# A change to a kernel

A Trainium2 kernel in raw Bass. Each change is traced through the code before it is run; then its result is given, and at the end why.

## The inputs

From the reference program:

~~~python
D_MODEL = 1024
BATCH = 1
SEQ = 1024
DEPTH = 1
DEC_BATCH = 8
DEC_SEQ = 16
PAST_LEN = 1024
CHUNK = 64
GMLP_CHUNK = 128
GMLP_WIDTH = D_MODEL // 2
GMLP_HEADS = 4
GMLP_HEAD_DIM = GMLP_WIDTH // GMLP_HEADS
SSM_WIDTH = D_MODEL - GMLP_WIDTH
SSM_GROUP = 16
SSM_GROUPS = SSM_WIDTH // SSM_GROUP
SSM_STATE = 64
MIX_WIDTH = GMLP_WIDTH + SSM_WIDTH
IN_WIDTH = 2 * GMLP_WIDTH + SSM_WIDTH
N_EXPERTS = 16
N_EXPERT_GROUPS = 4
EXPERTS_PER_GROUP = N_EXPERTS // N_EXPERT_GROUPS
TOP_K = 2
D_EXPERT = D_MODEL // 2
EPS = 1e-6
DT_MIN = 1e-3
DT_MAX = 1e-1
kernel_name = 'hybrid_gmlp_s5_moe_stream_step'
F32 = jnp.float32
~~~

The reference program's inputs, by name, type and shape:

~~~text
x_prompt: float32 [1, 1024, 1024]
x_sample: float32 [8, 16, 1024]
c_prompt: float32 [1, 1024]
c_sample: float32 [8, 1024]
state_s5_re: float32 [1, 8, 32, 64]
state_s5_im: float32 [1, 8, 32, 64]
w_ada: float32 [1, 1024, 6144]
b_ada: float32 [1, 6144]
g_norm_mix: float32 [1, 1024]
g_norm_ffn: float32 [1, 1024]
w_in: float32 [1, 1024, 1536]
gmlp_v_gain: float32 [1, 512]
gmlp_w_spatial: float32 [1, 4, 128, 128]
gmlp_b_spatial: float32 [1, 4, 128]
s5_a_re: float32 [1, 32, 64]
s5_a_im: float32 [1, 32, 64]
s5_log_dt: float32 [1, 32]
s5_b_re: float32 [1, 32, 64, 16]
s5_b_im: float32 [1, 32, 64, 16]
s5_c_re: float32 [1, 32, 16, 64]
s5_c_im: float32 [1, 32, 16, 64]
s5_d: float32 [1, 32, 16]
s5_w_glu: float32 [1, 512, 512]
s5_b_glu: float32 [1, 512]
w_out: float32 [1, 1024, 1024]
w_router: float32 [1024, 16]
b_router: float32 [16]
w_gate: float32 [1, 16, 1024, 512]
w_up: float32 [1, 16, 1024, 512]
w_down: float32 [1, 16, 512, 1024]
g_final: float32 [1024]
~~~

## The kernel

This version passes the check below. Parts that the changes do not touch are left out, as marked.

~~~python
import math
from contextlib import ExitStack
import concourse.bass as bass
from concourse import mybir
ALU = mybir.AluOpType
ACT = mybir.ActivationFunctionType
AX = mybir.AxisListType
F32 = mybir.dt.float32
I32 = mybir.dt.int32
BF16 = mybir.dt.bfloat16
F32R = mybir.dt.float32r
P = 128
D = 1024
KD = D // P
SEQ, DB, DS = 1024, 8, 16
NT = (SEQ + DB * DS) // P
TP = SEQ // P
# ... lines 18 to 20 left out
GW = D // 2
# ... lines 22 to 28 left out
SB = 2
# ... lines 30 to 53 left out
def hybrid_step(nc, x_prompt, x_sample, c_prompt, c_sample, state_re, state_im, w_ada, b_ada, g_mix, g_ffn,
# ... lines 55 to 58 left out
    with ctx:
# ... lines 60 to 94 left out
        vn = area("RC", 0, NT, GW)
# ... lines 96 to 100 left out
        X1 = area("RE", 0, NT, D)
# ... lines 102 to 113 left out
        junk_h = area("RT", 2048, 512).bitcast(BF16)
# ... lines 115 to 133 left out
        gfb = area("RD", 0, 2, D)
# ... lines 135 to 143 left out
        OUT_REST = area("RB", 3072, D)
# ... lines 145 to 152 left out
        w_hi = [rounded(f"w_hi{n}", "RA", n * SLW, SLW)[:, :] if n < 9 else rounded(f"w_hi{n}", "RG", D + (n - 9) * SLW, SLW)[:, :]
# ... lines 154 to 157 left out
        wv_raw, wv_lo = rounded("wv_raw", "RW", 8192, KD, 512, dt=F32), rounded("wv_lo", "RW", 8192, KD, 512)
        wv_hi = rounded("wv_hi", "RB", 0, KD, 512)
# ... lines 160 to 162 left out
        wo_raw = [rounded(f"wo_raw{h}", "RW", 4096 * (1 + h), KD, 512, dt=F32) for h in range(2)]
        wo_lo = [rounded(f"wo_lo{h}", "RW", 4096 * (1 + h), KD, 512) for h in range(2)]
        wo_hi = [rounded("wo_hi0", "RW", 0, KD, 512), rounded("wo_hi1", "RA", 5120, KD, 512)]
        m_hi = rounded("m_hi", "RD", 0, 2, KD, P)
        u_lo = rounded("u_lo", "RB", 0, KG, TOK)
        b_lo = rounded("b_lo", "RC", 0, KG, TOK)
        WO_PIECES = [(0, 0), (0, 2), (0, 4), (0, 6), (1, 4), (1, 6), (1, 0), (1, 2)]
# ... lines 170 to 175 stand in the diff
        fin = area("RW", 8192, 4, D)
        diag = area("RA", 0, 2, NT, P)
        last_rows, last_rowsT = area("RA", 2304, AHEAD, P), area("RA", 6144, AHEAD, P)
        comb = area("RA", 4096, 2, D)
        gfin = area("RG", 0, D)
# ... lines 181 to 203 left out
        st = sb("st", [P, 6, NT])
# ... lines 205 to 223 left out
        eps = sb("eps", [P, 1])
        b64, total = area("RC", 2560, 32, parts=1), area("RC", 2592, 4, parts=1)
        at_place = area("RT", 0, NT * P).bitcast(BF16).rearrange("p (j n) -> p j n", n=P)
        in_block = area("RG", D, 2 * NT, COLS)
        num = area("RG", 2 * D, 2 * NT * COLS).bitcast(BF16).rearrange("p (r j n) -> p r j n", r=2, n=COLS)
        blk = area("RG", 3 * D, 2 * NT)
        list_f = area("RG", 3 * D + 64, COLS)
        place = area("RG", 3 * D + 128, 2 * NT)
        pos_i, place_i = (area("RG", 3 * D + 256 + 32 * n, 2 * NT).bitcast(I32) for n in range(2))
        of_last = area("RG", 3 * D + 192, 2, 2, AHEAD)
# ... lines 234 to 251 stand in the diff
        def chained(eng, s):
            count = [0]
            def link(ins):
# ... lines 255 to 263 left out
        LDW = [S["ld_w0"], S["ld_w1"], S["ld_w2"], S["ld_w3"]]
        slot_at = [ring[:, 0], ring[:, 1], ring[:, 2], area("RC", 0, KD, 512)]
        LANDINGS = {item: 16 * [i for i in SLOT_OF if SLOT_OF[i] == slot].index(item) + 16 for item, slot in SLOT_OF.items()}
# ... lines 267 to 273 left out
        def turn_bank(item):
            return B[4 + IN_TURN.index(item) % 2]
        def bank_free(eng, item):
            at = IN_TURN.index(item)
# ... lines 278 to 298 left out
        def c_rows(eng, r, c_in):
            for h in range(2):
                for a_in in range(2):
                    src = c_in[0, 16 * h:16 * h + 16].rearrange("(gg a) q p -> a gg q p", a=2)[a_in]
                    eng.dma_start(crow[:, 2 * r + h, SS * a_in:SS * a_in + SS], src).then_inc(S["ld_c"], 16)
        @block.sync
        def _(sp):
            sp.dma_start(rows[0:8, 0], c_prompt.rearrange("a (k p) -> (a k) p", p=P)).then_inc(S["ld_vec"], 16)
            sp.dma_start(rows[8:72, 0], c_sample.rearrange("a (k p) -> (a k) p", p=P)).then_inc(S["ld_vec"], 16)
            sp.dma_start(rows[0:48, 1], b_ada.rearrange("a (k p) -> (a k) p", p=P)).then_inc(S["ld_mlp"], 16)
            sp.dma_start(rows[48:56, 1], g_mix.rearrange("a (k p) -> (a k) p", p=P)).then_inc(S["ld_mlp"], 16)
            sp.dma_start(rows[56:64, 1], g_ffn.rearrange("a (k p) -> (a k) p", p=P)).then_inc(S["ld_mlp"], 16)
            sp.dma_start(rows[64:68, 1], b_glu.rearrange("a (k p) -> (a k) p", p=P)).then_inc(S["ld_mlp"], 16)
# ... lines 312 to 335 left out
            def y_store(s):
                sp.wait_ge(S["y_sb"], s + 1)
                for pos in range(L):
                    sp.dma_start(y_d[64 * s:64 * s + 64, pos].rearrange("(g q) c -> q g c", q=SQ),
                                 U[SQ * pos:SQ * pos + SQ, 4 * s:4 * s + 4]).then_inc(S["y_out" if s < 6 else "y_last"], 16)
            def y_load(j):
                sp.dma_start(yT[:, j], y_d[P * j:P * j + P].rearrange("p s c -> p (s c)")).then_inc(S["y_in" if j < KG - 1 else "y_in_last"], 16)
            for s in range(PR // SB):
                if s < 7:
                    sp.wait_ge(S["ada_used"], 5 + s)
# ... lines 346 to 355 left out
            sp.wait_ge(S["y_last"], 16 * L * 2)
            y_load(KG - 1)
            load("out", 0, wo_raw[0][:, :, :])
            sp.wait_ge(S["ada_used"], 12)
            load("out", 1, wo_raw[1][:, :, :])
            sp.dma_start(X1[:, 0:TP], x_prompt[0].rearrange("(t p) d -> p t d", p=P)).then_inc(S["ld_xres"], 16)
            sp.dma_start(X1[:, TP], xs_rows).then_inc(S["ld_xres"], 16)
# ... lines 363 to 378 left out
            slices(slice(0, 1), None, (*EARLY, *range(EARLY[0])))
            sp.wait_ge(S["wo_ps"], 2 * NT)
            slices(slice(0, 1), None, range(2 * KE, SLOTS))
# ... lines 382 to 387 left out
            block_weights(0, slice(1, 2), TOP)
# ... lines 389 to 393 left out
            block_weights(11, slice(4, 5), BN)
            before_last = sp.value_load(nblk[0:1, 2:3], min_val=NE - 2, max_val=NE + EXTRA - 2)
            last_small = sp.value_load(nblk[0:1, 3:4], min_val=NE - 3, max_val=NE + EXTRA - 3)
            with sp.Fori(NE - 3, before_last) as i:
                block_weights(i - 1, bass.ds(i + 2, 1), XB)
# ... lines 399 to 409 stand in the diff
        def _(gp):
            g = nc.gpsimd
            lk = chained(gp, S["chain_g"])
# ... lines 413 to 416 left out
            g.memset(eps[:, :], EPS).then_inc(S["consts"], 1)
            gp.dma_start(arow[0:PR, 0], a_re[0].rearrange("(g a) p -> g (a p)", a=2)).then_inc(S["ld_s5a"], 16)
            gp.dma_start(arow[0:PR, 1], a_im[0].rearrange("(g a) p -> g (a p)", a=2)).then_inc(S["ld_s5a"], 16)
            gp.dma_start(dtnat[0:PR], log_dt[0].rearrange("(g a) -> g a", a=2)).then_inc(S["ld_s5a"], 16)
            gp.dma_start(dqnat[0:SG], d_skip[0]).then_inc(S["ld_s5a"], 16)
            g.memset(MT, 0.0).then_inc(S["zeroed"], 1)
            for r, (s_in, b_in) in enumerate(((state_re, b_re), (state_im, b_im))):
                gp.dma_start(bnat[:, r], b_in[0].rearrange("(g a) p q -> (a p) g q", a=2)).then_inc(S["ld_s5"], 16)
                gp.dma_start(srow[:, r], s_in[0].rearrange("b (g a) p -> (b g) (a p)", a=2)).then_inc(S["ld_s5"], 16)
# ... lines 426 to 439 left out
            for dst, pattern, base, each in ((tok_low[:, :], [[0, 1]], 0, 1), (tok_high[:, :, :], [[0, 2], [P, NT]], 0, 0)):
                g.iota(dst, pattern=pattern, base=base, channel_multiplier=each, allow_small_or_imprecise_dtypes=True).then_inc(S["zeroed"], 1)
            gp.wait_ge(S["tables"], 1)
            gp.wait_ge(S["tables"], 2)
            for s in range(PR // SB):
                sl = slice(SB * s, SB * s + SB)
# ... lines 446 to 466 left out
            gp.dma_start(wr[:, :, 0:NE], w_router.rearrange("(k p) n -> p k n", p=P)).then_inc(S["ld_wr"], 16)
# ... lines 468 to 479 left out
            for dst, pattern, base in ((firsts, [[P, COLS]], 0), (places, [[1, P]], 0)):
                g.iota(dst, pattern=pattern, base=base, channel_multiplier=0, allow_small_or_imprecise_dtypes=True).then_inc(S["zeroed"], 1)
            lk(g.memset(zf, 0.0))
            gp.dma_start(ys_d[NE * STRIDE:YROWS].rearrange("(p a) (b n) -> p (a b) n", p=64, n=256),
                         zf[0:64].unsqueeze(1).to_broadcast([64, (EXTRA + 1) * XB // 64 * 4, 256])).then_inc(S["ys_zero"], 16)
            main_rows = ys_d[0:NE * STRIDE].rearrange("(b n) (c m) -> n b c m", n=STRIDE, m=256)
            for ranks, n in ((slice(0, 1), BN), (slice(2, WIDE), BN), (slice(WIDE, MIDDLE), MID), (slice(MIDDLE, NE - 1), P)):
                for r in range(ranks.start, ranks.stop):
                    gp.dma_start(main_rows[n:STRIDE, r], zf[0:STRIDE - n].unsqueeze(1).to_broadcast([STRIDE - n, 4, 256])).then_inc(S["ys_zero"], 16)
            for r in (NE - 2, NE - 1):
                gp.dma_start(main_rows[0:P, r], zf[:, :].unsqueeze(1).to_broadcast([P, 4, 256])).then_inc(S["ys_zero"], 16)
# ... lines 491 to 504 left out
            def block_rows(i, at, n):
                gp.wait_ge(S["xt2_ps"], 2 * i)
                gp.sem_inc(S["idx_seen"], 1)
                gp.dma_start(idx[:, 0:2 if n > P else 1], list_d[:, at]).then_inc(S["idx_in"], 16)
                gp.wait_ge(S["idx_in"], 16 * i)
                gp.sem_inc(S["idx_seen"], 1)
# ... lines 511 to 518 left out
            block_rows(12, slice(8, 10), BN)
            with gp.Fori(NE - 3, before_last) as i:
                block_rows(i, bass.ds(i + NE + 2, 1), XB)
            block_rows(before_last, slice(10, 12), BN)
            block_rows(last_block, slice(2 * NE - 4, 2 * NE - 3), XB)
            gp.wait_ge(S["ys_zero"], 16 * 17)
            gp.wait_ge(S["out_d"], 32 * last_block + 16)
            gp.sem_inc(S["idx_seen"], 1)
            gp.wait_ge(S["w_used"], SLOTS * last_block + 4)
            gp.sem_inc(S["idx_seen"], 1)
            def gather_choices(t):
                if t >= 4:
                    gp.wait_ge(S["comb_used"], t - 3)
# ... lines 532 to 537 left out
            gp.sem_inc(S["idx_seen"], 1)
            gather_choices(2)
            gp.wait_ge(S["out_d"], 32 * n_blocks + 16)
# ... lines 541 to 546 stand in the diff
            lk = chained(act, S["chain_s"])
            for n in range(TP // 2):
                act.dma_start(x_pair[n], x_prompt[0].rearrange("(n t p) d -> n p t d", p=P, t=2)[n]).then_inc(S[f"ld_x{n}"], 16)
            act.dma_start(xin[TP], xs_rows).then_inc(S["ld_x4"], 16)
            act.dma_start(wsrow, w_sp[0].rearrange("h i j -> i h j")).then_inc(S["ld_ws"], 16)
            def x_sumsq(t):
                act.wait_ge(S[f"ld_x{t // 2}"], 16)
                lk(a.activation(junk_x, xin[t], ACT.Square, accum_out=st[:, 0, t:t + 1]))
                a.activation(st[:, 1, t:t + 1], st[:, 0, t:t + 1], ACT.Sqrt, scale=1.0 / D, bias=eps[:, 0:1]).then_inc(S["sq_done"], 1)
            def x_columns(t):
                act.wait_ge(S["xt_ps"], t + 1)
                a.copy(hT[:, 4:8, P * t:P * t + P], B[2 * (t % 2) + 1][:, :].rearrange("p (k m) -> p k m", k=4)).then_inc(S["xr_s"], 1)
            def modulation_rows(c):
                act.wait_ge(S["ada_used"], c + 1)
                if c:
                    act.wait_ge(S["ada_ps"], c)
                a.copy(arows, ada_bank(c)[:, :]).then_inc(S["ada_rows"], 1)
            act.wait_ge(S["setup_ps"], 1)
# ... lines 565 to 568 left out
            act.wait_ge(S["setup_ps"], 3)
            a.copy(vecT[:, :], B[6][:, 0:68]).then_inc(S["setup_sb"], 1)
            a.copy(aT[:, :, :], B[7][:, 0:32].rearrange("p (r g) -> p r g", r=2)).then_inc(S["cond_t"], 1)
            a.copy(q[:, 0], B[7][:, 32:48]).then_inc(S["dt_in"], 1)
# ... lines 573 to 576 left out
            act.wait_ge(S["setup_ps"], 4)
            a.copy(h0[:, :, :, :], B[7][:, 128:384].rearrange("p (r b g) -> p r b g", r=2, b=DB)).then_inc(S["cond_t"], 1)
            a.copy(cc, B[6][:, :].rearrange("p (r g q) -> p r g q", r=2, g=PR)).then_inc(S["cond_t"], 1)
            a.copy(dq[:, :], B[7][0:SQ, 48:48 + SG]).then_inc(S["cond_t"], 1)
            act.wait_ge(S["dt_in"], 1)
            a.activation(q[:, 1], q[:, 0], ACT.Exp).then_inc(S["dt_in"], 1)
            modulation_rows(0)
            act.wait_ge(S["mg_in"], 1)
            a.activation(q[:, 4], q[:, 2], ACT.Exp).then_inc(S["dt_in"], 1)
            a.activation(q[:, 5], q[:, 2], ACT.Exp, scale=float(L)).then_inc(S["dt_in"], 1)
            act.wait_ge(S["setup_ps"], 5)
            a.copy(wT[:, :, :], B[2][:, :].rearrange("p (h i) -> p h i", h=GH)).then_inc(S["ws_done"], 1)
            modulation_rows(1)
            modulation_rows(2)
            act.wait_ge(S["mg_in"], 2)
            a.activation(sincos, angle, ACT.Sin).then_inc(S["dt_in"], 1)
            modulation_rows(3)
            act.wait_ge(S["am_done"], 1)
            for at, n in ((0, 384), (384, 384), (768, 256)):
                for k in range(4, KD):
# ... lines 597 to 603 stand in the diff
                a.copy(hm_hi[:, t % 2], hT[:, :, P * t:P * t + P]).then_inc(S["hmh_done"], 1)
            for n in range(12):
                j, tb = divmod(n, 3)
# ... lines 607 to 609 left out
                a.copy(ubT[:, j % 2, :, 48 * tb:48 * tb + 48],
# ... lines 611 to 623 left out
                if n == 6:
                    act.dma_start(brt[:, :], b_router.partition_broadcast(P)).then_inc(S["ld_ws"], 16)
            for n in range(SG // 8):
                act.wait_ge(S["kt_ps"], n + 1)
                for o in range(2):
                    last = a.copy(KT[:, 8 * n + o:8 * n + 8:2], kt_bank(n, o)[0:SQ, :].rearrange("p (g m) -> p g m", g=4))
                last.then_inc(S["kt_sb"], 1)
            act.wait_ge(S["tables"], 3)
            act.dma_start(vgain, v_gain[0].partition_broadcast(P)).then_inc(S["ld_gain"], 16)
            act.dma_start(bsp, b_sp[0].partition_broadcast(P)).then_inc(S["ld_gain"], 16)
            for t in range(NT):
# ... lines 635 to 637 left out
                a.activation(vn[:, t], v_bank(t)[:, :], ACT.Gelu_apprx_tanh).then_inc(S["v_gelu"], 1)
            act.wait_ge(S["stats_v"], NT)
            a.activation(st[:, 2], st[:, 3], ACT.Sqrt, bias=eps[:, 0:1]).then_inc(S["std_v"], 1)
# ... lines 641 to 644 left out
            def g_columns(s):
# ... lines 646 to 648 left out
                a.copy(gt, B[2][:, :].rearrange("p (r g m) -> p r g m", r=2, g=SB)).then_inc(S["g_sb"], 1)
            def y_gelu(s):
                act.wait_ge(S["y_ps"], s + 1)
                for o in range(2):
                    last = a.activation(U[:, 4 * s + o:4 * s + 4:2], B[1 + 2 * o][:, 0:SB * CH].rearrange("p (g c) -> p g c", g=SB),
                                        ACT.Gelu_apprx_tanh)
# ... lines 655 to 661 stand in the diff
            u_gelu(1)
            for s in range(PR // SB):
                for n in U_OF_STEP[s]:
# ... lines 665 to 673 left out
            act.wait_ge(S["setup_ps"], 6)
            a.copy(fsr, B[2][:, :].rearrange("p (r m) -> p r m", r=4)).then_inc(S["setup_sb"], 1)
            act.wait_ge(S["mix_ps"], NT)
            act.wait_ge(S["am_done"], 2)
            def widen(dst, src, first):
                a.copy(dst.rearrange("p (k b s) -> p k b s", k=KD, b=DB),
                       src[:, first:first + KD, 1:NC].unsqueeze(3).to_broadcast([P, KD, DB, DS])).then_inc(S["wide_in"], 1)
            for n, (src, first) in ((1, (Af, 0)), (3, (modT, 24)), (5, (modT, 16))):
                widen(bc[:, n], src, first)
            def wide_rows(n):
                act.wait_ge(S["bc_ps"], n + 1)
                for h in range(2):
                    last = a.copy(bc[:, n, 512 * h:512 * h + 512], B[2 * (n % 2) + h][:, :])
# ... lines 687 to 693 stand in the diff
                src, at = (uT, 0) if part == 0 else (bT, KG)
                a.copy(m_hi[:, t % 2, at:at + KG], src[:, :, P * t:P * t + P]).then_inc(S["mh_done"], 1)
            for n in range(16):
# ... lines 697 to 700 left out
                a.activation(ytm[n % 2], glu_bank(n)[:, 0:288], ACT.Sigmoid, bias=vecT[:, 64 + j:65 + j]).then_inc(S["sig_sb"], 1)
# ... lines 702 to 716 left out
            def h2_columns(t):
                if t >= 2:
                    act.wait_ge(S["lg_ps"], t - 1)
                for h in range(2):
                    act.wait_ge(S["h2t_ps"], 2 * t + h + 1)
                    a.copy(h2T[:, t % 2, 4 * h:4 * h + 4], B[h][:, :].rearrange("p (k m) -> p k m", k=4)).then_inc(S["h2t_sb"], 1)
                act.dma_start(h2_d[P * t:P * t + P], h2r[:, t % 2]).then_inc(S[f"h2_out{t % 2}"], 16)
            def logit_rows(t):
                act.wait_ge(S["lg_ps"], t + 1)
                if t:
                    act.wait_ge(S["lg_done"], t)
                a.copy(lgT, B[2][:, P * (t % 2):P * (t % 2) + P]).then_inc(S["lg_sb"], 1)
            def high_parts(i, *slots):
                for n in slots:
                    act.wait_ge(LDS[n], 16 * i + 16)
                    a.copy(w_hi[n], w_raw[n]).then_inc(S["hi_done"], 1)
            for t in range(NT):
                act.wait_ge(S["x1_done"], t + 1)
                lk(a.activation(junk_h, X1[:, t], ACT.Square, accum_out=st[:, 0, t:t + 1]))
                a.activation(st[:, 1, t:t + 1], st[:, 0, t:t + 1], ACT.Sqrt, scale=1.0 / D, bias=eps[:, 0:1]).then_inc(S["ss_done"], 1)
# ... lines 737 to 750 left out
            act.dma_start(gfin, g_final.partition_broadcast(P)).then_inc(S["ld_gain"], 16)
            act.wait_ge(S["route_dve"], 1)
# ... lines 753 to 780 left out
            def small_block_on_act(i, first_row, following):
# ... lines 782 to 801 left out
                a.copy(OUT[:, 0:512], B[4][:, :]).then_inc(S["out_main"], 2)
                act.wait_ge(S["w_used"], SLOTS * i + SLOTS)
                a.copy(OUT[:, 512:1024], B[5][:, :]).then_inc(S["out_sb"], 1)
# ... lines 805 to 809 left out
            def block_on_act(i, first_row, n, following):
                rest = n - P
                for pair in range(KE // 2):
# ... lines 813 to 818 left out
                    for f in (2 * pair, 2 * pair + 1) if rest < P else ():
                        act.wait_ge(S["he_full"], 2 * (KE * i + f) + 1)
                        a.copy(he_l[:, f, BN:BN + rest], he_h[:, f, P:n]).then_inc(S["he_rest"], 1)
# ... lines 822 to 825 left out
                for m in range(2):
                    act.wait_ge(S["down_ps"], 4 * i + m + 1)
                    a.copy(OUT[:, 512 * m:512 * m + 512], B[4 + m][:, :]).then_inc(S["out_main"], 1)
                for m in range(2):
# ... lines 830 to 835 left out
                    else:
                        last = a.copy(OUT_REST[0:rest, 512 * m:512 * m + 512], B[6 + m][REST:REST + rest, :])
# ... lines 838 to 847 left out
            act.wait_ge(S["ys_zero"], 16 * 17)
# ... lines 849 to 857 left out
            with act.Fori(NE - 3, before_last) as i:
                small_block_on_act(i, XB * i + (NE + 2) * XB, BN)
            block_on_act(before_last, 5 * STRIDE, BN, XB)
# ... lines 861 to 870 stand in the diff
            pe.wait_ge(S["consts"], 1)
            pe.wait_ge(S["ld_vec"], 16 * 2)
            T.transpose(B[5][:, 128:200], rows[0:72, 0], ident[0:72, 0:72]).then_inc(S["setup_ps"], 1)
            def modulation(c):
# ... lines 875 to 880 left out
                last.then_inc(S["ada_used"], 1)
# ... lines 882 to 893 left out
            def x_turned(t):
                pe.wait_ge(S["x_norm"], t + 1)
                if t >= 2:
                    pe.wait_ge(S["xr_v"], t - 1)
                    pe.wait_ge(S["xr_s"], t - 1)
                turned(xin[t], t, 2 * (t % 2)).then_inc(S["xt_ps"], 1)
            pe.wait_ge(S["ld_mlp"], 16 * 4)
            T.transpose(B[6][:, 0:68], rows[0:68, 1], ident[0:68, 0:68]).then_inc(S["setup_ps"], 1)
            pe.wait_ge(S["ld_s5a"], 16 * 4)
            pe.wait_ge(S["dt_wide"], 1)
# ... lines 904 to 906 left out
            T.transpose(B[7][:, 32:48], dtrow[0:PR].rearrange("p a s -> p (a s)"), ident[0:PR, 0:PR]).then_inc(S["setup_ps"], 1)
            for t in range(8):
                x_turned(t)
            pe.wait_ge(S["ld_s5"], 16 * 4)
            pe.wait_ge(S["ld_c"], 16 * 8)
# ... lines 912 to 916 left out
            last.then_inc(S["setup_ps"], 1)
# ... lines 918 to 921 left out
            pe.wait_ge(S["ld_ws"], 16)
            pe.wait_ge(S["xr_v"], 8)
            pe.wait_ge(S["xr_s"], 8)
            for h in range(GH):
                last = T.transpose(B[2][:, P * h:P * h + P], wsrow[:, h], ident[:, :])
            last.then_inc(S["setup_ps"], 1)
# ... lines 928 to 946 left out
            for gp in range(PR):
# ... lines 948 to 950 left out
                for r in range(2):
                    for lo in (0, SS):
                        last = T.matmul(kt_bank(n, lo // SS)[0:SQ, P * (gp % 4):P * (gp % 4) + P], bb[lo:lo + SS, r, gp, :],
# ... lines 954 to 960 stand in the diff
                    pe.wait_ge(S["v_gelu"], t - 3)
                pe.wait_ge(S["hml_done"], t + 1)
                for k in range(KD):
                    o = v_bank(t)[:, :]
                    T.matmul(o, hm_hi[:, t % 2, k], wv_hi[:, k], start=(k == 0), stop=False)
                    T.matmul(o, hm_hi[:, t % 2, k], wv_lo[:, k], start=False, stop=False)
                    last = T.matmul(o, hm_low_of(t)[:, k], wv_hi[:, k], start=False, stop=(k == KD - 1))
# ... lines 968 to 976 left out
            def mix(t):
# ... lines 978 to 982 left out
                if t == TP:
# ... lines 984 to 1049 left out
            def spread(n, src, first, own, banks=0):
                if n >= 2:
                    pe.wait_ge(S["bc_sb"], min(n - 1, 6))
                if n % 2:
                    pe.wait_ge(S["wide_in"], n // 2 + 1)
# ... lines 1055 to 1073 left out
            pe.wait_ge(S["y_in_last"], 16)
# ... lines 1075 to 1093 left out
            def router(t):
                if t == 0:
                    pe.wait_ge(S["ld_wr"], 16)
# ... lines 1097 to 1103 left out
            def logits(t):
                pe.wait_ge(S["lg_sb"], t + 1)
                T.matmul(B[3][:, 256 + NE * t:256 + NE * t + NE], lgT, sel[:, :], start=True, stop=True).then_inc(S["lg_done"], 1)
            for t in range(NT):
                for h in range(2):
                    n = 2 * t + h
# ... lines 1110 to 1116 stand in the diff
                            pe.wait_ge(S["ml_done"], 2 * t + k // KG + 1)
                        m_h, m_l = m_hi[:, t % 2, k], (u_lo if k < KG else b_lo)[:, k % KG, P * t:P * t + P]
                        T.matmul(o, m_h, wo_hi[h][:, k], start=(k == 0), stop=False)
                        T.matmul(o, m_h, wo_lo[h][:, k], start=False, stop=False)
                        last = T.matmul(o, m_l, wo_hi[h][:, k], start=False, stop=(k == KD - 1))
# ... lines 1122 to 1137 left out
            for n in (6, 7):
                spread(n, modT, 40, gfb[:, 1], banks=4)
            spun(6, 0, bc[:, 1, 0:512])
            pe.wait_ge(S["consts"], 3)
            pe.wait_ge(S["route_dve"], 2)
# ... lines 1143 to 1148 left out
            last.then_inc(S["route_pe"], 1)
            pe.wait_ge(S["bc_sb"], 8)
            spun(9, 0, gfb[:, 0, 0:512])
            pe.wait_ge(S["route_dve"], 4)
            pe.wait_ge(S["std_v"], 3)
# ... lines 1154 to 1158 left out
            last.then_inc(S["route_pe"], 1)
# ... lines 1160 to 1194 left out
            def small_block_on_pe(i, following):
# ... lines 1196 to 1224 left out
                for f in range(KE):
# ... lines 1226 to 1228 left out
                    if f == 1 and not more:
# ... lines 1230 to 1232 left out
                        last.then_inc(S["route_pe"], 1)
# ... lines 1234 to 1283 left out
            for t in range(NT):
                pe.wait_ge(S["diag_done"], t + 2)
                pe.wait_ge(S[f"comb_in{t % 4}"], 32 * (t // 4) + 32)
                if t >= 4:
                    pe.wait_ge(S["comb_taken"], t - 3)
                for h in range(2):
# ... lines 1290 to 1295 stand in the diff
                    pe.wait_ge(S["out_sb"], last_block + 2)
                for h in range(2) if t < AHEAD else ():
                    last = T.matmul(B[2 * (t % 4) + h][:, :], last_rows[:, t], OUT[:, 512 * h:512 * h + 512], start=False, stop=True)
                last.then_inc(S["comb_used"], 1)
        @block.vector
        def _(dve):
            v = nc.vector
            lk = chained(dve, S["chain_v"])
            def tt(o, a, b, op):
                return v.tensor_tensor(o, a, b, op)
            def cmul(o, x, y, t):
                lk(tt(t[0], x, y[0], ALU.mult))
                lk(tt(t[1], x, y[1], ALU.mult))
                lk(tt(o[:, 0], t[0][:, 0], t[1][:, 1], ALU.subtract))
# ... lines 1310 to 1314 left out
            def x_normalised(t):
                dve.wait_ge(S["sq_done"], t + 1)
                lk(v.reciprocal(st[:, 4, t:t + 1], st[:, 1, t:t + 1]))
                v.tensor_scalar(xin[t], xin[t], st[:, 4, t:t + 1], None, ALU.mult).then_inc(S["x_norm"], 1)
            def x_columns(t):
                dve.wait_ge(S["xt_ps"], t + 1)
                v.tensor_copy(hT[:, 0:4, P * t:P * t + P], B[2 * (t % 2)][:, :].rearrange("p (k m) -> p k m", k=4)).then_inc(S["xr_v"], 1)
            dve.wait_ge(S["ld_s5a"], 16 * 4)
            v.tensor_copy(dtrow[0:PR], dtnat[0:PR].unsqueeze(2).to_broadcast([PR, 2, SS])).then_inc(S["dt_wide"], 1)
# ... lines 1324 to 1329 left out
            dve.wait_ge(S["dt_in"], 2)
            tt(q[:, 2], aT[:, 0], q[:, 1], ALU.mult).then_inc(S["mg_in"], 1)
# ... lines 1332 to 1356 left out
            v.tensor_scalar(angle, angle, 3.1415925, -3.1415925, ALU.min, ALU.max).then_inc(S["mg_in"], 1)
# ... lines 1358 to 1364 left out
            dve.wait_ge(S["xr_v"], NT)
# ... lines 1366 to 1369 left out
            dve.wait_ge(S["xr_s"], NT)
# ... lines 1371 to 1375 left out
            dve.wait_ge(S["dt_in"], 5)
# ... lines 1377 to 1389 left out
            lk(v.reciprocal(q[:, 14], q[:, 14]))
# ... lines 1391 to 1396 left out
            lk(tt(q[:, 16], q[:, 16], q[:, 17], ALU.subtract))
            lk(tt(q[:, 16], q[:, 16], q[:, 14], ALU.mult))
            dve.wait_ge(S["ld_s5"], 16 * 4)
# ... lines 1400 to 1407 left out
            dve.wait_ge(S["setup_ps"], 5)
            lk(tt(W[:, 0], wtmp, wtmp2, ALU.subtract))
            lk(tt(wtmp, lam[1], cx[0], ALU.mult))
            lk(tt(wtmp2, lam[0], cx[1], ALU.mult))
# ... lines 1412 to 1419 stand in the diff
                    for r in range(2):
                        dve.wait_ge(S[f"ub_out{r}"], 16 * KG // 2)
                tt(hm_low_of(t), hT[:, :, P * t:P * t + P], hm_hi[:, t % 2], ALU.subtract).then_inc(S["hml_done"], 1)
# ... lines 1423 to 1425 left out
            dve.wait_ge(S["ada_used"], 1)
# ... lines 1427 to 1445 left out
            for t in range(NT):
# ... lines 1447 to 1449 left out
                lk(v.bn_stats(bn6[:, t % 2], vn[:, t]))
                lk(v.bn_aggr(mv[:, t], bn6[:, t % 2]))
                v.tensor_copy(st[:, 3, t:t + 1], mv[:, t, 1:2]).then_inc(S["stats_v"], 1)
            dve.wait_ge(S["std_v"], 1)
            dve.wait_ge(S["ld_gain"], 32)
            lk(v.reciprocal(st[:, 5], st[:, 2]))
# ... lines 1456 to 1462 stand in the diff
                dve.wait_ge(S["mix_ps"], t + 1)
                src = turn_bank(("mix", t))[:, :]
                if t < TP:
# ... lines 1466 to 1476 left out
            for s in range(PR // SB):
                sl = slice(SB * s, SB * s + SB)
                Er, Ei = (E[:, r, sl].unsqueeze(1).to_broadcast(both) for r in range(2))
                l8r, l8i = (LP[:, r, sl, L:L + 1].unsqueeze(1).to_broadcast(small_both) for r in range(2))
                hs = h0[:, :, :, sl].rearrange("p r b g -> p r g b")
# ... lines 1482 to 1486 left out
                lk(tt(mid[:, 0], p0[:, 0], p1[:, 1], ALU.subtract))
# ... lines 1488 to 1497 left out
                tt(fs[:, :, 1:NC, sl].rearrange("p r b g -> p r g b"), p0, vin[:, :, :, CP + 1:CH:2], ALU.add).then_inc(S["v5_used"], 1)
                lk(tt(t0[:, 0], t0[:, 0], t1[:, 1], ALU.add))
                lk(tt(t0[:, 1], t0[:, 1], t1[:, 0], ALU.subtract))
# ... lines 1501 to 1509 left out
                lk(tt(h[:, 0, :, 1:CP + 1], t0[:, 0], t1[:, 1], ALU.subtract))
                lk(tt(h[:, 1, :, 1:CP + 1], t0[:, 1], t1[:, 0], ALU.add))
                lk(v.tensor_copy(fs[:, :, 0, sl], h[:, :, :, CP]))
# ... lines 1513 to 1521 left out
                                   op0=ALU.add, op1=ALU.mult).then_inc(S["am_done"], 1)
            for t in (6, 7, 8):
# ... lines 1524 to 1531 stand in the diff
                lo, src, at = (u_lo, uT, 0) if part == 0 else (b_lo, bT, KG)
                tt(lo[:, :, sl], src[:, :, sl], m_hi[:, t % 2, at:at + KG], ALU.subtract).then_inc(S["ml_done"], 1)
# ... lines 1534 to 1551 left out
            for t in range(NT):
                c = 0 if t < TP else 1
                for h in range(2):
                    n = 2 * t + h
                    sl = slice(512 * h, 512 * h + 512)
                    dve.wait_ge(S["wo_ps"], n + 1)
                    tt(wtm[:, h], B[4 + n % 4][:, :], bc[:, 4 + c, sl], ALU.mult).then_inc(S["wo_used"], 1)
# ... lines 1559 to 1568 left out
                for h in range(2):
                    sl = slice(512 * h, 512 * h + 512)
                    lk(v.scalar_tensor_tensor(out=h2r[:, t % 2, sl], in0=X1[:, t, sl], scalar=st[:, 4, t:t + 1], in1=bc[:, c, sl],
                                              op0=ALU.mult, op1=ALU.mult))
                    tt(h2r[:, t % 2, sl], h2r[:, t % 2, sl], bc[:, 2 + c, sl], ALU.add).then_inc(S["h2_rows"], 1)
# ... lines 1574 to 1576 left out
            def low_parts(i, *slots):
                for n in slots:
                    dve.wait_ge(S["hi_done"], SLOTS * i + n + 1)
                    tt(w_lo[n], w_raw[n], w_hi[n], ALU.subtract).then_inc(S["lo_done"], 1)
# ... lines 1581 to 1720 left out
            def small_block_on_dve(i, following):
# ... lines 1722 to 1724 left out
                for pair in range(2):
                    sl = slice(256 * pair, 256 * pair + 256)
# ... lines 1727 to 1737 left out
            def block_on_dve(i, n, following):
                rest = n - P
                for pair in range(KE // 2):
# ... lines 1741 to 1749 left out
                    for f in (2 * pair, 2 * pair + 1):
# ... lines 1751 to 1756 left out
                        tt(he_l[:, f, 0:n], full, he_h[:, f, 0:n], ALU.subtract).then_inc(S["he_done"], 1)
# ... lines 1758 to 1761 left out
                for m in range(2) if rest < P else ():
                    dve.wait_ge(S["rest_sb"], 2 * i + m + 1)
                    sl = slice(512 * m, 512 * m + 512)
# ... lines 1765 to 1767 left out
            def first_low(*slots):
                for n in slots:
                    dve.wait_ge(S["hi_done"], len(EARLY) + n + 1)
                    tt(w_lo[n], w_raw[n], w_hi[n], ALU.subtract).then_inc(S["lo_done"], 1 if n + 1 < EARLY[0] else 1 + len(EARLY))
# ... lines 1772 to 1793 left out
            dve.wait_ge(S["ld_gain"], 48)
            dve.wait_ge(S["bc_sb"], 8)
            def combined(t):
# ... lines 1797 to 1818 stand in the diff
        'w_gate', 'w_up', 'w_down', 'g_final']
_OUTS = [(1, SEQ, D), (DB, DS, D), (1, 1, SG, SS), (1, 1, SG, SS), (1, DB, SG, SS), (1, DB, SG, SS), (1, DB, DS, GW)]
def kernel(**inputs):
# ... lines 1822 to 1836 left out
~~~

## The check

Each version is built for the chip and then run in the instruction-level simulator with its race detector on. The run must end, and the outputs must be finite and agree with the reference within bounds. A version can fail by a data race, a semaphore race, a deadlock, NaN or inf, wrong values, a read of memory that it has not written, or a refusal by the build. The simulator fills memory that was never written with NaN and refuses most reads of bytes that still belong to an earlier tile.

## Change 1, to the kernel above

~~~diff
--- before.py
+++ after.py
@@ -170,6 +170,7 @@
         SLICE_ORDER = [(kind, (pair, kh)) for pair in range(KE // 2) for kind in ("gate", "up") for kh in range(2)] \
             + [("down", f) for f in range(KE)]
         SMALL_ORDER = [(kind, q) for q in range(KD // 2) for kind in ("gate", "up")] + SLICE_ORDER[2 * KE:]
+        POOL_TILES = (3, 5, 7)
         PARTS = ((0, 0), (0, 1), (1, 0))
         EARLY = (5, 6, 7)
         YA = area("RW", 0, 4, 2, D)
@@ -234,18 +235,18 @@
         B = [ctx.enter_context(nc.psum_tensor(f"bank{i}", [P, 512], F32)) for i in range(6)]
         V = ctx.enter_context(nc.psum_tensor("bank67", [P, 2, 512], F32))
         B += [V[:, 0, :], V[:, 1, :]]
-        names = ("ld_wr lg_sb lg_done y_last y_in_last ld_w3 ld_s5a setup_ps ada_used xr_v xr_s ld_x4 vn_mid diag_done comb_taken dt_wide route_dve route_pe ld_ws ys_zero idx_seen wide_in ld_gain ld_vec ld_s5 ld_c ld_mlp ld_x0 ld_x1 ld_x2 ld_x3 ld_w0 "
+        names = ("ld_wr lg_sb lg_done y_last y_in_last ld_w3 ld_s5a setup_ps ada_used xr_v xr_s ld_x4 rows_scaled diag_done comb_taken dt_wide route_dve route_pe ld_ws ys_zero idx_seen wide_in ld_gain ld_vec ld_s5 ld_c ld_mlp ld_x0 ld_x1 ld_x2 ld_x3 ld_w0 "
                  "ld_w1 ld_w2 ld_xres consts zeroed cond_t setup_sb tables kt_ps kt_sb "
                  "mt_placed ada_rows ada_ps ada_sb am_done sq_done x_norm xt_ps ht_sb_v ht_sb_s "
                  "ub_ps ub_sb ub_out0 ub_out1 u_in v_ps v_gelu v_done v_out uu_ps u_sb g_nat g_ps g_sb "
                  "v5_ps v5_used h_done ws_done mix_ps mix_sb y_ps y_sb y_out y_in glu_ps sig_sb b_done bc_ps "
                  "bc_sb wo_ps wo_used x1_done ss_done h2_rows h2_out0 h2_out1 h2t_ps h2t_sb lg_ps "
-                 "wv_hi_done wv_lo_done hmh_done hml_done wo_hi_done wo_lo_done mh_done ml_done "
+                 "hmh_done hml_done w_hi_done w_lo_done mh_done ml_done "
                  "place_done list_sb list_out tab_done idx_in rows_in xt2_ps xt2_sb gate_done "
                  "up_done he_full silu_done he_done w_used hi_done lo_done xh_done down_ps out_sb out_d het_ps "
                  "out_main rest_sb he_rest comb_in0 comb_in1 comb_in2 comb_in3 comb_used fin_ss fin_rs "
                  "fin_done y_done0 y_done1 y_done2 y_done3 fs_out chain_v chain_s chain_g wdiag "
-                 "dt_in mg_in stats_v std_v ").split()
+                 "dt_in mg_in stats_v std_v fin_pool scaled ").split()
         S = {n: sem(n) for n in names}
         LDS = [sem(f"ld_slice{n}") for n in range(SLOTS)]
         block = ctx.enter_context(nc.Block())
@@ -399,11 +400,16 @@
             block_weights(last_small, slice(5, 6), BN)
             block_weights(before_last, slice(NE - 2, NE - 1), XB)
             for t in range(NT):
-                sp.wait_ge(S["fin_done"], t + 1)
-                dst = y_prompt[0].rearrange("(t p) d -> t p d", p=P)[t] if t < TP else y_sample.rearrange("b s d -> (b s) d")
-                sp.dma_start(dst, fin[:, t % 4]).then_inc(S[f"y_done{t % 4}"], 16)
+                if t < TP:
+                    by_pool = t in POOL_TILES
+                    sp.wait_ge(S["fin_pool" if by_pool else "fin_done"], sum((u in POOL_TILES) == by_pool for u in range(t + 1)))
+                    sp.dma_start(y_prompt[0].rearrange("(t p) d -> t p d", p=P)[t], fin[:, t % 4]).then_inc(S[f"y_done{t % 4}"], 16)
+            for h in range(2):
+                sl = slice(512 * h, 512 * h + 512)
+                sp.wait_ge(S["fin_done"], TP - len(POOL_TILES) + h + 1)
+                sp.dma_start(y_sample.rearrange("b s d -> (b s) d")[:, sl], fin[:, TP % 4, sl]).then_inc(S[f"y_done{TP % 4}"], 16)
             for r in range(4):
-                sp.wait_ge(S[f"y_done{r}"], 16 * len(range(r, NT, 4)))
+                sp.wait_ge(S[f"y_done{r}"], 16 * len(range(r, NT, 4)) if r else 16 * 4)
             sp.wait_ge(S["fs_out"], 64)
             sp.wait_ge(S["v_out"], 16)
         @block.gpsimd
@@ -541,6 +547,9 @@
             gp.sem_inc(S["idx_seen"], 1)
             for t in range(AHEAD, NT):
                 gather_choices(t)
+            for t in POOL_TILES:
+                gp.wait_ge(S["rows_scaled"], NT + POOL_TILES.index(t) + 1)
+                g.tensor_tensor(fin[:, t % 4], fin[:, t % 4], gfin, ALU.mult).then_inc(S["fin_pool"], 1)
         @block.scalar
         def _(act):
             a = nc.scalar
@@ -597,7 +606,7 @@
                     last = a.activation(hT[:, k, at:at + n], hT[:, k, at:at + n], ACT.Identity, scale=Am[:, k, 0:1], bias=modT[:, k, 0:1])
                 last.then_inc(S["ht_sb_s"], 1)
             def v_weights_high(k):
-                a.copy(wv_hi[:, k], wv_raw[:, k]).then_inc(S["wv_hi_done"], 1)
+                a.copy(wv_hi[:, k], wv_raw[:, k]).then_inc(S["w_hi_done"], 1)
             def v_columns_high(t):
                 if t >= 2:
                     act.wait_ge(S["v_ps"], t - 1)
@@ -655,7 +664,7 @@
                 last.then_inc(S["y_sb"], 1)
             act.wait_ge(S["stats_v"], NT + 1)
             for t in range(NT):
-                a.activation(vn[:, t], vn[:, t], ACT.Identity, scale=st[:, 5, t:t + 1], bias=st[:, 3, t:t + 1]).then_inc(S["vn_mid"], 1)
+                a.activation(vn[:, t], vn[:, t], ACT.Identity, scale=st[:, 5, t:t + 1], bias=st[:, 3, t:t + 1]).then_inc(S["rows_scaled"], 1)
                 if t == 1:
                     g_columns(0)
             u_gelu(0)
@@ -687,7 +696,7 @@
                 last.then_inc(S["bc_sb"], 1)
             def wo_high(piece):
                 h, k = WO_PIECES[piece]
-                a.copy(wo_hi[h][:, k:k + 2], wo_raw[h][:, k:k + 2]).then_inc(S["wo_hi_done"], 1)
+                a.copy(wo_hi[h][:, k:k + 2], wo_raw[h][:, k:k + 2]).then_inc(S["w_hi_done"], 1)
             def m_high(t, part):
                 if t >= 2 and part == 0:
                     act.wait_ge(S["wo_ps"], 2 * t - 2)
@@ -861,10 +870,24 @@
             small_block_on_act(last_block, LAST_AT, 0)
             for t in range(2, NT):
                 gate_diagonals(t)
-            for t in range(NT):
+            def rows_scaled(t):
+                act.wait_ge(S["scaled"], t + 1)
+                if t >= 4:
+                    act.wait_ge(S[f"y_done{t % 4}"], 16 * (t // 4))
+                a.activation(fin[:, t % 4], X1[:, t], ACT.Copy, scale=st[:, 4, t:t + 1]).then_inc(S["rows_scaled"], 1)
+            for t in range(TP):
                 act.wait_ge(S["fin_ss"], t + 1)
                 lk(a.activation(junk_h, X1[:, t], ACT.Square, accum_out=st[:, 0, t:t + 1]))
                 a.activation(st[:, 1, t:t + 1], st[:, 0, t:t + 1], ACT.Sqrt, scale=1.0 / D, bias=eps[:, 0:1]).then_inc(S["fin_rs"], 1)
+                if t - 1 in POOL_TILES:
+                    rows_scaled(t - 1)
+            act.wait_ge(S["fin_ss"], TP + 1)
+            lk(a.activation(junk_h[:, 0:512], X1[:, TP, 0:512], ACT.Square, accum_out=st[:, 0, TP:NT]))
+            lk(a.activation(st[:, 2, TP:NT], st[:, 0, TP:NT], ACT.Identity, scale=1.0 / D, bias=eps[:, 0:1]))
+            rows_scaled(TP - 1)
+            act.wait_ge(S["fin_ss"], TP + 2)
+            lk(a.activation(junk_h[:, 512:1024], X1[:, TP, 512:1024], ACT.Square, accum_out=st[:, 5, TP:NT]))
+            a.activation(st[:, 1, TP:NT], st[:, 5, TP:NT], ACT.Sqrt, scale=1.0 / D, bias=st[:, 2, TP:NT]).then_inc(S["fin_rs"], 1)
         @block.tensor
         def _(pe):
             T = nc.tensor
@@ -954,7 +977,7 @@
                                         W[lo:lo + SS, r, gp, 0:L, :], start=(r == 0), stop=(r == 1))
                 if gp % 4 == 3:
                     last.then_inc(S["kt_ps"], 1)
-            pe.wait_ge(S["wv_lo_done"], KD)
+            pe.wait_ge(S["w_lo_done"], KD)
             pe.wait_ge(S["kt_sb"], 2)
             for t in range(NT):
                 if t >= 4:
@@ -1110,7 +1133,7 @@
                     if n >= 4:
                         pe.wait_ge(S["wo_used"], n - 3)
                     if t == 0:
-                        pe.wait_ge(S["wo_lo_done"], 4 + 4 * h)
+                        pe.wait_ge(S["w_lo_done"], KD + 4 + 4 * h)
                     o = B[4 + n % 4][:, :]
                     for k in range(KD):
                         if h == 0 and k % KG == 0:
@@ -1290,6 +1313,8 @@
                     for k in range(2):
                         last = T.matmul(B[2 * (t % 4) + h][:, :], diag[:, k, t], YA[:, t % 4, k, 512 * h:512 * h + 512],
                                         start=(k == 0), stop=(k == 1 and t >= AHEAD))
+                    if t == TP and h == 0:
+                        last.then_inc(S["comb_used"], 1)
                 if t == 0:
                     pe.wait_ge(S["out_main"], 2 * last_block + 2)
                     pe.sem_inc(S["idx_seen"], 1)
@@ -1412,8 +1437,8 @@
             v.scalar_tensor_tensor(out=W[:, 1], in0=wtmp, scalar=-1.0, in1=wtmp2, op0=ALU.mult,
                                    op1=ALU.subtract).then_inc(S["tables"], 1)
             for k in range(KD):
-                dve.wait_ge(S["wv_hi_done"], k + 1)
-                tt(wv_lo[:, k], wv_raw[:, k], wv_hi[:, k], ALU.subtract).then_inc(S["wv_lo_done"], 1)
+                dve.wait_ge(S["w_hi_done"], k + 1)
+                tt(wv_lo[:, k], wv_raw[:, k], wv_hi[:, k], ALU.subtract).then_inc(S["w_lo_done"], 1)
             def v_columns_low(t):
                 dve.wait_ge(S["hmh_done"], t + 1)
                 if t == 2:
@@ -1456,7 +1481,7 @@
             v.scalar_tensor_tensor(out=st[:, 3], in0=mv[:, :, 0], scalar=-1.0, in1=st[:, 5], op0=ALU.mult,
                                    op1=ALU.mult).then_inc(S["stats_v"], 1)
             for t in range(NT):
-                dve.wait_ge(S["vn_mid"], t + 1)
+                dve.wait_ge(S["rows_scaled"], t + 1)
                 last = tt(vn[:, t], vn[:, t], vgain, ALU.mult)
             last.then_inc(S["v_done"], 1)
             def mixed(t):
@@ -1524,8 +1549,8 @@
                 mixed(t)
             def wo_low(piece):
                 h, k = WO_PIECES[piece]
-                dve.wait_ge(S["wo_hi_done"], piece + 1)
-                tt(wo_lo[h][:, k:k + 2], wo_raw[h][:, k:k + 2], wo_hi[h][:, k:k + 2], ALU.subtract).then_inc(S["wo_lo_done"], 1)
+                dve.wait_ge(S["w_hi_done"], KD + piece + 1)
+                tt(wo_lo[h][:, k:k + 2], wo_raw[h][:, k:k + 2], wo_hi[h][:, k:k + 2], ALU.subtract).then_inc(S["w_lo_done"], 1)
             def m_low(t, part):
                 dve.wait_ge(S["mh_done"], 2 * t + part + 1)
                 sl = slice(P * t, P * t + P)
@@ -1797,22 +1822,34 @@
                 dve.wait_ge(S["comb_used"], t + 1)
                 for h in range(2):
                     sl = slice(512 * h, 512 * h + 512)
-                    last = tt(comb[:, t % 2, sl], B[2 * (t % 4) + h][:, :], gfb[:, 0 if t < TP else 1, sl], ALU.mult)
+                    last = tt(comb[:, t % 2, sl], B[2 * (t % 4) + h][:, :], gfb[:, 0, sl], ALU.mult)
                 last.then_inc(S["comb_taken"], 1)
                 dve.wait_ge(S["comb_taken"], t + 1)
                 tt(X1[:, t], X1[:, t], comb[:, t % 2], ALU.add).then_inc(S["fin_ss"], 1)
             def finished(t):
                 dve.wait_ge(S["fin_rs"], t + 1)
-                lk(v.reciprocal(st[:, 4, t:t + 1], st[:, 1, t:t + 1]))
+                v.reciprocal(st[:, 4, t:t + 1], st[:, 1, t:t + 1]).then_inc(S["scaled"], 1)
+                if t in POOL_TILES:
+                    return
+                dve.wait_ge(S["scaled"], t + 1)
                 if t >= 4:
                     dve.wait_ge(S[f"y_done{t % 4}"], 16 * (t // 4))
-                v.scalar_tensor_tensor(out=fin[:, t % 4], in0=X1[:, t], scalar=st[:, 4, t:t + 1], in1=gfin,
-                                       op0=ALU.mult, op1=ALU.mult).then_inc(S["fin_done"], 1)
-            for t in range(NT):
+                for sl in (slice(0, D),) if t < TP else (slice(0, 512), slice(512, D)):
+                    v.scalar_tensor_tensor(out=fin[:, t % 4, sl], in0=X1[:, t, sl], scalar=st[:, 4, t:t + 1], in1=gfin[:, sl],
+                                           op0=ALU.mult, op1=ALU.mult).then_inc(S["fin_done"], 1)
+            for t in range(TP):
                 combined(t)
                 if t:
                     finished(t - 1)
-            finished(NT - 1)
+            for h in range(2):
+                sl = slice(512 * h, 512 * h + 512)
+                dve.wait_ge(S["comb_used"], TP + h + 1)
+                tt(comb[:, 0, sl], B[2 * (TP % 4) + h][:, :], gfb[:, 1, sl], ALU.mult).then_inc(S["comb_taken"], 1)
+                dve.wait_ge(S["comb_taken"], TP + h + 1)
+                tt(X1[:, TP, sl], X1[:, TP, sl], comb[:, 0, sl], ALU.add).then_inc(S["fin_ss"], 1)
+                if h == 0:
+                    finished(TP - 1)
+            finished(TP)
 _INS = ['x_prompt', 'x_sample', 'c_prompt', 'c_sample', 'state_s5_re', 'state_s5_im', 'w_ada', 'b_ada', 'g_norm_mix',
         'g_norm_ffn', 'w_in', 'gmlp_v_gain', 'gmlp_w_spatial', 'gmlp_b_spatial', 's5_a_re', 's5_a_im', 's5_log_dt',
         's5_b_re', 's5_b_im', 's5_c_re', 's5_c_im', 's5_d', 's5_w_glu', 's5_b_glu', 'w_out', 'w_router', 'b_router',
~~~

### Trace

1. Hunks in order.
 - `POOL_TILES = (3, 5, 7)` is added.
 - The name list drops `vn_mid`, `wv_hi_done`, `wv_lo_done`, `wo_hi_done`, `wo_lo_done` and gains `rows_scaled`, `w_hi_done`, `w_lo_done`, `fin_pool`, `scaled`.
 - SP stores tiles 0..7 on `fin_pool` or `fin_done`, then y_sample in two halves; the last `y_done0` wait becomes 64.
 - Pool multiplies `fin[:, t % 4]` by `gfin` in place for the three tiles.
 - ACT renames semaphores and adds `rows_scaled(t)`, which writes `fin`; tile 8's sum of squares is split in two, through `st[:, 0]`, `st[:, 2]`, `st[:, 5]`.
 - PE renames its waits and gives an extra `comb_used` after half 0 of tile 8.
 - DVE renames its waits, adds `scaled`, returns early for Pool tiles and splits tile 8 into halves.

2. Semaphore total: five names go and five come, so the number allocated does not change. The 256 of the Trainium skill's overview is approached no closer.

3. `w_hi_done`. ACT's `v_weights_high(k)` gives 1..8 (KD = 8), `wo_high(piece)` then 9..16. DVE waits `k + 1` = 1..8, then `KD + piece + 1` = 9, 12 and 16 for pieces 0, 3 and 7. Could a wo increment satisfy a wv wait? Both are on ACT; its queue is strict FIFO by the Trainium skill's ScalarE facts, and the wv copies precede everything that leads to the wo loads. The increment that reaches a count is therefore fixed. `w_lo_done` comes from DVE alone: PE waits 8, then `KD + 4 + 4 * h` = 12 and 16. These are the old 4 and 8 shifted by 8. The call sites are partly left out, but the old waits demanded eight increments in each group.

4. `rows_scaled`. The vn loop gives 1..9, and DVE waits 1..9 there. Later ACT calls give 10, 11, 12. Pool waits `NT + index + 1` = 10, 11, 12 for tiles 3, 5, 7. ACT's calls come at loop t=4 (tile 3), t=6 (tile 5), and after the loop `rows_scaled(TP - 1)` (tile 7). At t=1, 2, 3, 5 and 7, t-1 is 0, 1, 2, 4, 6, none of them listed. The order and number match.

5. First trips of the tail. DVE: `combined(0)` gives `fin_ss` 1, `combined(1)` gives 2, `finished(0)` waits `fin_rs` 1, the reciprocal gives `scaled` 1 and DVE waits for it before reading `st[:, 4, 0]`. That wait replaces `lk`, so the same-engine read after write that the Trainium skill's VectorE page warns of is covered. The store gives `fin_done` 1.

6. Middle trip, tile 3. DVE runs `combined(4)` (`fin_ss` 5), then `finished(3)` with `fin_rs` 4, giving `scaled` 4, and returns. ACT at t=4 gives `fin_rs` 5, then waits `scaled` 4 and writes `fin[:, 3]`. Does any earlier user of that part of RW remain unordered? ACT follows DVE's `scaled`, so it inherits the order that protected DVE's own writes there, and DVE wrote nothing to slot 3. X1[:, 3] and st[:, 4, 3] come before `scaled` 4. Pool waits `rows_scaled` 10, then writes in place and gives `fin_pool` 1. Does Pool know that `gfin` has landed? DVE waits `ld_gain` 48 before the tail, and the chain DVE, `scaled`, ACT, `rows_scaled`, Pool carries that on. The operands are fp32 in SBUF, all starting on partition 0; Pool touches no PSUM.

7. Slot reuse. Tile 4 on DVE waits `y_done0` 16 (tile 0); tile 5 on ACT waits `y_done1` 16 (tile 1); tile 6 on DVE `y_done2` 16; tile 7 on ACT `y_done3` 16 (tile 3, stored after Pool); tile 8 on DVE `y_done0` 32 (tiles 0 and 4). Each wait requires every increment issued until then, so no partial DMA completion can fill the count.

8. SP counts. Non-Pool tiles 0, 1, 2, 4, 6 wait `fin_done` 1, 2, 3, 4, 5; Pool tiles wait `fin_pool` 1, 2, 3. The halves wait `8 - 3 + h + 1` = 6, 7, and DVE's two stores for tile 8 give 6 and 7. Finally `y_done0` gets 16+16+16+16 = 64, and the others 32 each, as waited.

9. Could the tail deadlock? Pool first issues gathers up to tile 8, which waits `comb_used` 5; PE reaches that at t=4, needing only `comb_taken` 1. After that Pool needs ACT alone. DVE at tile 6 needs tile 2's store. ACT's `rows_scaled(5)` needs tile 1's store and `scaled` 6, which DVE gives in `finished(5)` right after `combined(6)`. ACT's t=6 needs `fin_ss` 7, which is before that. No cycle appears.

10. Last trip. PE at t=8 waits `comb_taken` 5, given by `combined(4)`. Half 0 goes to bank 0 with `comb_used` 9, half 1 to bank 1 with 10; the trailing inc belongs to half 1's last matmul. DVE reads bank 0 while PE writes bank 1: distinct banks. The t < AHEAD additions touch neither, as tile 8 lies in `range(AHEAD, NT)`, which supplies its gather. DVE: half 0 gives `comb_taken` 9, is waited at 9, then `fin_ss` 9; half 1 gives 10 and 10. `comb[:, 0]` was last read by DVE in `combined(6)`, and later waits in `combined(7)` and `finished` lie between.

11. ACT after its loop waits `fin_ss` 9, squares half 0 into st[:, 0, 8] under `lk`, then forms sum/D + eps in st[:, 2, 8] under `lk`. It calls `rows_scaled(7)`, needing `scaled` 8. Is DVE stuck before that? After half 0 DVE runs `finished(7)`, needing `fin_rs` 8, already given by ACT at t=7. DVE then proceeds to half 1 and `fin_ss` 10; ACT squares half 1 into st[:, 5, 8] under `lk` and takes Sqrt(sum2/D + st[:, 2, 8]). That equals the root of the full mean plus eps. `fin_rs` 9 releases `finished(8)`. The old contents of st columns 2 and 5 belong to the v statistics, long finished on the chain to ACT.

12. Does accum_out add to an old value? st[:, 0] is reused in three phases with no clearing in the printed code, so it must overwrite for earlier phases to be right. `ACT.Copy` with a [P, 1] scale: the Trainium skill's ScalarE page gives scale as an immediate or per-partition operand whichever table is read. No bias is passed, so nothing else is needed.

13. Weighing. The riskiest new access is the three-engine use of `fin` slots 3 and 1: ACT writes, Pool rewrites, SP stores. `rows_scaled` 10..12, `fin_pool` 1..3 and the `y_done` waits order all of it. The merged semaphores have one incrementing engine each. The left-out lines leave a small doubt. The forecast is a pass.

Verdict before the run: it passes the check (chance of passing: 88 in 100).

### Result

The version passed the check. It also gave the right result on a Trainium2 chip.

## Why change 1 passed

A near version deadlocked:

~~~text
DeadlockException: Deadlock detected!
simulate(): machine quiescent with 5 timeline(s) still parked — deadlock:
  The program has branches, so an instruction said to be still to come may never run.
  Core 0: SP is stuck at I-946 (EventSemaphore, just after kernel.py:410): y_done1 (Sem230) is 32 and must be >= 48. Everything found on this core that adds to it has run; SP I-933 (DMACopy, kernel.py:406) is the last in program order.
  Core 0: PE is stuck at I-9315 (EventSemaphore, just after kernel.py:1314): barrier_Pool_Activation_PE_DVE_SP_release (Sem97) is 0 and must be >= 1. PL I-9322 (EventSemaphore) would add 4, but comes 1 instruction after I-9321, where PL is stuck.
[cut]
~~~

From that version to this one:

~~~diff
--- before.py
+++ after.py
@@ -410,5 +410,5 @@
                 sp.dma_start(y_sample.rearrange("b s d -> (b s) d")[:, sl], fin[:, TP % 4, sl]).then_inc(S[f"y_done{TP % 4}"], 16)
             for r in range(4):
-                sp.wait_ge(S[f"y_done{r}"], 16 * len(range(r, NT + 1, 4)) if r else 16 * 4)
+                sp.wait_ge(S[f"y_done{r}"], 16 * len(range(r, NT, 4)) if r else 16 * 4)
             sp.wait_ge(S["fs_out"], 64)
             sp.wait_ge(S["v_out"], 16)
~~~

The SP queue's closing waits are the easiest place to slip, because y_sample now leaves in two DMAs while the prompt tiles still leave in one each. Slot 0 gets tiles 0 and 4 plus both halves of tile 8: four DMAs, 64. Slots 1 to 3 get two each: 32. The line `16 * len(range(r, NT, 4)) if r else 16 * 4` asks for exactly that, with NT = 9.

The near version wrote `range(r, NT + 1, 4)`. For r = 1 that counts 1, 5 and 9, so it waited for 48. Its message says `y_done1` is 32 and must be >= 48, and that every DMA adding to it has run. Slots 2 and 3 still gave 32, so only this count was wrong.

The rule comes from the code and the message: a wait may ask for no more than the program adds. The Trainium skill adds that a DMA raises its semaphore by 16, and only the full count means that all its data landed.

The shared slots hold as well. ACT waits `scaled` and, from tile 4 on, `y_done`, Pool waits `rows_scaled` at 10, 11 and 12, and SP waits `fin_pool` at 1, 2 and 3, before each next access. For tile 8, PE's extra `comb_used` lets DVE read bank 0 while PE writes bank 1.

The trace in hindsight. Step 8 decided it: it recounted 64 for `y_done0` and 32 for the other three, and the near version missed the one for `y_done1`, asking for 48. Steps 4, 7, 9, 10 and 11 hold on a recount, `fin_done` 6 and 7 and `comb_used` 9 and 10 included. No count is false; only step 9's "needing only `comb_taken` 1" is too narrow, since PE at t=4 also waits `diag_done` 6 and `comb_in0` 64. Some points rested on left-out lines or inference: the earlier users of the bytes under `fin` in step 6, the value of AHEAD in step 10, the old contents of `st` columns 2 and 5 in step 11, and the overwriting `accum_out` in step 12. The right result in simulator and chip supports all of these together without testing any alone.

To carry over. When one store of a ring slot is split in two, recount per slot the DMAs that raise its semaphore and compare each closing wait with 16 times that count, for the split slot and for the others.
